# A change to a kernel

A Trainium2 kernel in raw Bass. Each change is traced through the code before it is run; then its result is given, and at the end why.

## The inputs

From the reference program:

~~~python
D_MODEL = 1024
BATCH = 1
SEQ = 512
DEPTH = 2
HEAD_DIM = 64
A_Q_HEADS = 8
A_KV_HEADS = 2
A_GROUP = A_Q_HEADS // A_KV_HEADS
WINDOW = 128
BLOCK = 128
B_HEADS = 8
A_WIDTH = A_Q_HEADS * HEAD_DIM
A_KV_WIDTH = A_KV_HEADS * HEAD_DIM
B_WIDTH = B_HEADS * HEAD_DIM
ATTN_WIDTH = A_WIDTH + B_WIDTH
ATTN_SPLITS = (A_WIDTH, A_KV_WIDTH, A_KV_WIDTH, B_WIDTH, B_WIDTH, B_WIDTH, B_HEADS, ATTN_WIDTH)
ATTN_IN = sum(ATTN_SPLITS)
REL_BUCKETS = 32
REL_MAX_EXACT = 16
REL_MAX_DIST = 128
LRU_WIDTH = D_MODEL
LRU_BLOCKS = 8
LRU_BLOCK_W = LRU_WIDTH // LRU_BLOCKS
CONV_WIDTH = 4
LRU_C = 8.0
N_ATTN_LAYERS = (DEPTH + 1) // 2
N_LRU_LAYERS = DEPTH // 2
EPS = 1e-6
NSA_HEADS = 8
NSA_GROUPS = 2
NSA_HPG = NSA_HEADS // NSA_GROUPS
CMP_LEN = 32
CMP_STRIDE = 16
CMP_HIDDEN = 256
SEL_BLK = 64
N_SEL = 16
WINDOW_2 = 512
DSA_HEADS = 8
DSA_KV_RANK = 128
IDX_HEADS = 8
IDX_DIM = 64
DSA_TOPK = 256
DIFF_HEADS = 8
DIFF_DIM = 64
D_FF = 4 * D_MODEL
NUM_BUCKETS = 32
MAX_DISTANCE = 128
def setup_inputs(seed=0):
    out = dict(first_inputs(seed))
    for name, value in second_inputs(seed + 1).items():
        if name != "x":
            out[name + "_2"] = value
    return out
def setup_inputs(seed=0):
    import zlib
    import numpy as np
    out = dict(_drawn_inputs(seed))
    spreads = {}
    factors = {'rel_bias': 8.0,
     'norm_g': 6.516,
     'ada_b': 2.855,
     'attn_sinks': 8.0,
     'attn_b_f': 3.394,
     'lru_conv_b': 4.838,
     'lru_b_a': 8.0,
     'lru_b_x': 8.0,
     'ada_b_2': 3.618,
     'nsa_pe_k_2': 8.0,
     'nsa_w1_k_2': 3.467,
     'nsa_w2_k_2': 3.543,
     'dsa_kv_norm_2': 8.0,
     'diff_subln_2': 8.0}
    for name, (base, spread) in spreads.items():
        noise = np.random.default_rng([zlib.crc32(name.encode()), seed]).standard_normal(out[name].shape)
        drawn = base * np.exp(spread * noise) if base else spread * noise
        out[name] = __import__('jax').numpy.asarray(drawn.astype(out[name].dtype))
    for name, factor in factors.items():
        out[name] = (out[name] * factor).astype(out[name].dtype)
    return out
~~~

## The kernel

This version passes the check below. Parts that the changes do not touch are left out, as marked.

~~~python
import math
from contextlib import ExitStack
import concourse.bass as bass
from concourse import mybir
F32 = mybir.dt.float32
F32R = mybir.dt.float32r
ALU = mybir.AluOpType
ACT = mybir.ActivationFunctionType
AX = mybir.AxisListType
P = 128
S = 512
D = 1024
NC = D // P
NT = S // P
HD = 64
BLK = 1024
NEG = -1e30
NSTREAM = 3
NADA = 2
N_BUCKET = 32
NCMP = (S - 32) // 16 + 1
TOPK = min(256, S // 4)
DSCALE = HD ** -0.5
ALPHA = 4 ** 0.25
LAMBDA_INIT = 0.8 - 0.6 * math.exp(-0.3)
LRU_C = 8.0
ARENA = 16384
A_Q = 0
A_AK, A_BK, A_VA, A_VB, A_GT, A_BA = 4096, 4608, 6656, 7168, 9216, 13312
A_BC = 15360
A_XR, A_LG, A_XC = 0, 4224, 8320
XRW = S + 3
A_KS, A_KW, A_VN, A_CKT, A_CKN, A_IQ, A_IK, A_KC2 = 4096, 4608, 5120, 6144, 6656, 7168, 9216, 9728
A_GI, A_M2, A_HID, A_PEN, A_KCT, A_VCN = 11776, 11904, 13312, 13568, 14720, 14752
A_QL, A_OL = 7168, 8192
M2_K, M2_V, M2_UK, M2_UV, M2W = 0, 256, 384, 896, 1408
A_DK, A_DV = 4096, 8192
A_OHB, A_OHC, A_TAB = 0, 384, 1376
OHW = 1400
A_U = 9216
BAND, CBAND = 384, 992
COLS = {}
# ... lines 43 to 48 left out
NCOL = _n
C_ID, C_ONE, C_TRI, C_MC = 0, 128, 256, 384
NCONST = 384 + NT * NCMP
def tile_plan():
# ... lines 53 to 60 left out
    t += [("lcore", "G", ("wa", 0)), ("lcore", "G", ("wx", 0))]
    t += [("o2", "T", ("out", i)) for i in range(8)]
    t += [("ev1", "T", ("gi", 0)), ("ev1", "T", ("ik", 0))] + [("ev1", "T", ("iq", i)) for i in range(4)]
    t += [("ev2", "T", ("kvl", 0))]
    t += [("ev2", "T", ("q", i)) for i in range(8)] + [("ev2", "T", ("ks", 0)), ("ev2", "T", ("kw", 0))]
    t += [("ev2", "T", ("vn", i)) for i in range(2)]
    t += [("ev2", "T", ("kc2", i)) for i in range(4)]
    t += [("o3", "T", ("out", i)) for i in range(8)]
    for q in range(4):
        t += [("m1", "T", ("up", i)) for i in range(8)] + [("m1", "T", ("down", i)) for i in range(8)]
# ... lines 71 to 76 left out
TILES = tile_plan()
NTILE = len(TILES)
PHASE = {}
for _t, (_ph, _, _) in enumerate(TILES):
    PHASE.setdefault(_ph, []).append(_t)
T_INDEX = {t: n for n, t in enumerate(t for t in range(NTILE) if TILES[t][1] == "T")}
N_WIDTH = {"vb": 512, "dv0": 512, "dv1": 512}
TURNED = ("va", "gi", "vn")
EVAC = {}
# ... lines 86 to 90 left out
EVAC_ACT, EVAC_DVE = _count["act"], _count["dve"]
NGROUP = 18
ADA_FIRST = 16
ADA_AT = {}
def _plan_ada():
    n = ADA_FIRST
    for phase in ("p1", "o1", "lin", "o2", "ev1", "o3", "m1"):
        for m, t in enumerate(PHASE[phase]):
            k = min(2 if phase == "p1" and m % 3 == 2 and n < 48 else 1, 8 * NGROUP - n)
            if k > 0:
                ADA_AT[t] = list(range(n, n + k))
                n += k
    assert n == 144
_plan_ada()
STAT_AFTER = {t for ph in ("o1", "o2", "o3", "m1", "o4", "m2") for t in PHASE[ph][-7:]}
FIN_AT = {}
# ... lines 107 to 137 left out
ATT = attention_plan()
STEP = [s for phase in ("swa", "fgt", "nsa", "dsa", "dif") for s in ATT[phase]]
LAG_TR, LAG_PV, LAG_OUT = 3, 5, 9
LAG_POST = LAG_OUT + 4
def program(nc, W, WC, WA, X, CV, CC, OH, M2, UB, UC, OUT):
    ctx = ExitStack()
    with ctx:
        def sb(name, shape, dt=F32):
            return ctx.enter_context(nc.sbuf_tensor(name, shape, dt))
        def sem(name):
            return ctx.enter_context(nc.semaphore(name))
# ... lines 149 to 151 left out
        h_hi_at = (nc.sbuf_base + 31) // 32 * 32
        hH = sb("h_hi", [P, NC * S], F32R)
        h_lo_at = (nc.sbuf_base + 31) // 32 * 32
        hL = sb("h_lo", [P, NC * S], F32R)
        wraw = sb("w_raw", [P, NSTREAM, BLK])
        wH = sb("w_hi", [P, NSTREAM, BLK], F32R)
        wL = sb("w_lo", [P, NSTREAM, BLK], F32R)
        biasB = sb("bias_near", [P, 16, 256])
        PT = sb("probs_t", [P, 2, NT, S])
        E = sb("logits", [P, 4, S])
# ... lines 162 to 176 left out
        bank = [ctx.enter_context(nc.psum_tensor(f"bank{i}", [P, S], F32)) for i in range(8)]
        LB, SB, TB, OB, AB = bank[0:2], bank[2:4], bank[4:6], (bank[6], bank[1]), bank[7]
        NB = bank[0:4]
        def score_bank(s):
            return (bank[2], bank[3], bank[7] if s["kind"] in ("cmp", "sel", "win", "dsa") else bank[0])[s["i"] % 3]
        t8 = PT[:, :, :, :].rearrange("p a b s -> p (a b) s")
# ... lines 183 to 185 left out
        def ar(at, *dims):
            n = 1
            for d in dims:
                n *= d
            v = slab[:, at:at + n]
            if len(dims) == 2:
                return v.rearrange("p (a b) -> p a b", a=dims[0])
            if len(dims) == 3:
                return v.rearrange("p (a b c) -> p a b c", a=dims[0], b=dims[1])
            return v
        def col(name, a=0, b=None):
            lo, hi = COLS[name]
            return cv[:, lo + a:lo + b if b is not None else hi]
        def cmp_in(kv):
            return t8[:, 4 + 2 * kv:6 + 2 * kv, :].rearrange("p a s -> p (a s)")[:, 0:16 * 2 * NCMP]
        def turned_at(s):
            if s["kind"] == "cmp":
                return ar(A_KC2, 1, S), s["m"] - 3
            if s["kind"] in ("sel", "win"):
                return PT[:, int(s["kind"] == "win"), :, :], s["m"] - 3
            return PT[:, s["m"] % 2, :, :], s["m"] - 2
        def cmp_weights(kv, k):
            if kv:
                return cmp_w2[:, 256 * k:256 * k + 256]
            if k < 8:
                return ar(A_IQ, 8, 256)[:, k, :]
            return E[:, :, :].rearrange("p a s -> p (a s)")[:, 256 * (k - 8):256 * (k - 8) + 256]
        def stage_rows(what):
            return 32 if what[0] == "gi" else P
        def stage(what):
            at = {"va": A_GT + 7 * S, "gi": A_CKN, "vn": A_KC2 + (2 + what[1]) * S}[what[0]]
            return ar(at, S)[0:stage_rows(what), :]
        Q = ar(A_Q, 8, S)
# ... lines 219 to 230 left out
        lo_done = sem("w_lo_done")
        tile_done = sem("tile_done")
        evac_act = sem("evac_act")
        evac_dve = sem("evac_dve")
# ... lines 235 to 240 left out
        c_tanh = sem("c_silu")
        dve_chain = sem("dve_chain")
        act_chain = sem("act_chain")
        bias_mm = sem("bias_mm")
        bias_evac = sem("bias_evac")
        bias_out = sem("bias_stored")
        biasA_in, biasB_in, biasC_in = sem("bias_swa_in"), sem("bias_near_in"), sem("bias_cmp_in")
        x_set = sem("x_set")
        n_sq, n_stat, n_var, n_root = sem("norm_sq"), sem("norm_stat"), sem("norm_var"), sem("norm_root")
        n_diag, n_bcast, n_t = sem("norm_diag"), sem("norm_bcast"), sem("norm_t")
        h_hi, h_lo = sem("h_hi_done"), sem("h_lo_done")
        sq_done, g_hi_s, g_lo_s = sem("relu_sq"), sem("g_hi_done"), sem("g_lo_done")
        f_z, f_nz, f_e, f_row = sem("f_z"), sem("f_neg_abs"), sem("f_exp"), sem("f_row")
        f_tr, f_tok = sem("f_transposed"), sem("f_tokens_done")
        nf_diag, nf_mm, nf_copy = sem("nf_diag"), sem("nf_mm"), sem("nf_copy")
        at_sc, at_max, at_pr, at_nm = sem("scores"), sem("row_max"), sem("probs"), sem("probs_scaled")
        at_tr, at_pt, at_pv, at_oe = sem("probs_turned"), sem("pt_copied"), sem("pv_done"), sem("out_copied")
        aux_mm, aux_ev = sem("aux_mm"), sem("aux_evac")
        ix_s, ix_r, ix_a = sem("index_scores"), sem("index_relu"), sem("index_added")
        gi_done = sem("gates_done")
        lat_ev, lat_sq, lat_st, lat_v, lat_r = (sem("lat_copied"), sem("lat_sq"), sem("lat_stat"),
                                                sem("lat_var"), sem("lat_root"))
        lat_t, lat_n, lat_tt, lat_done = sem("lat_turned"), sem("lat_token"), sem("lat_back"), sem("lat_done")
        b_add, c_mm = sem("cmp_in"), sem("cmp_mm_hidden")
        wk_in, wv_in = sem("cmp_wk_in"), sem("cmp_wv_in")
        hid_done, kc_mm, kc_done = sem("cmp_hidden"), sem("cmp_mm"), sem("cmp_done")
        l_conv, l_mm, l_sig, l_ixc, l_te, l_m, l_sq, l_y = (sem("lru_conv"), sem("lru_mm"), sem("lru_sig"),
                                                            sem("lru_ixc"), sem("lru_exp"), sem("lru_m"),
                                                            sem("lru_root"), sem("lru_y"))
        l_lam, l_lam2 = sem("lru_lam"), sem("lru_lam2")
        l_zero = sem("lru_zero")
        dl_p, dl_mm, dl_e, dl_done = sem("dlam_prod"), sem("dlam_sum"), sem("dlam_exp"), sem("dlam_done")
        d_sq, d_st, d_v, d_r, d_diag, d_bc, d_y = (sem("diff_sq"), sem("diff_stat"), sem("diff_var"),
                                                   sem("diff_root"), sem("diff_diag"), sem("diff_bcast"),
                                                   sem("diff_y"))
        out_s = sem("out_stored")
        X_SETS = {"o3": 1, "m1": 2, "o4": 3, "m2": 4}
        block = ctx.enter_context(nc.Block())
        H_ORDER = ["n0", "y1", "n1", "xc", "y2", "n2", "y3", "n3", "n4", "y4", "n5"]
        h_base = {name: 8 * n for n, name in enumerate(H_ORDER)}
        H_OF_PHASE = {"p1": "n0", "o1": "y1", "lin": "n1", "o2": "y2", "ev1": "n2", "o3": "y3", "m1": "n3",
                      "od": "n4", "o4": "y4", "m2": "n5"}
        @block.sync
        def _(sp):
            sp.dma_start(cv[:, :], CV).then_inc(consts_in, 16)
            sp.dma_start(cc[:, :], CC).then_inc(consts_in, 16)
            sp.dma_start(slab[0:34, 0:OHW], OH).then_inc(consts_in, 16)
            sp.dma_start(x[:, :, :], X.rearrange("p (c s) -> p c s", c=NC)).then_inc(x_in, 16)
            def ada_block(n):
                if n >= NADA:
                    sp.wait_ge(ada_used, n - NADA + 1)
                sp.dma_start(adaw[:, n % NADA, :], WA[n]).then_inc(ada_in[n % NADA], 16)
            def weight_block(t):
                if t >= NSTREAM:
                    sp.wait_ge(lo_done, t - NSTREAM + 1)
                sp.dma_start(wraw[:, t % NSTREAM, :], W[t]).then_inc(raw_in[t % NSTREAM], 16)
            def skew(U, at, step, pattern):
                return bass.AP(U.tensor, U.offset + at, [[step, 16]] + pattern)
            for n in range(4):
                ada_block(n)
            sp.wait_ge(bias_evac, 1)
            u = slab[0:24, A_U:A_U + BAND]
            sp.dma_start(UB, u.unsqueeze(1).to_broadcast([24, 16, BAND])).then_inc(bias_out, 16)
            sp.dma_start(UC, slab[0:24, A_U + BAND:A_U + BAND + CBAND]).then_inc(bias_out, 16)
            for n in range(4, ADA_FIRST):
                ada_block(n)
            for t in range(NTILE):
                weight_block(t)
                if 2 <= t < 10:
                    sp.wait_ge(bias_out, 32)
                    a = t - 2
                    at = slice(16 * a, 16 * a + 16)
                    band = 16 * BAND
                    sp.dma_start(biasA[at], skew(UB, P - 1 - 16 * a, BAND - 1,
                                                 [[band, 8], [1, 256]])).then_inc(biasA_in, 16)
                    sp.dma_start(biasB[at], skew(UB, 8 * band + P - 1 - 16 * a, BAND - 1,
                                                 [[band, 16], [1, 256]])).then_inc(biasB_in, 16)
                    for qb in range(NT):
                        sp.dma_start(biasC[at, :, qb, :], skew(UC, 8 * CBAND + 31 - 8 * qb - a, 62,
                                                               [[CBAND, 8], [1, NCMP]])).then_inc(biasC_in, 16)
                for n in ADA_AT.get(t, []):
                    ada_block(n)
                if t == PHASE["ev2"][6]:
                    sp.wait_ge(ix_a, 24)
                    sp.dma_start(ar(A_IQ, 2048), WC[0][:, 0:2048]).then_inc(wk_in, 16)
                    sp.dma_start(E[:, :, :].rearrange("p a s -> p (a s)"), WC[0][:, 2048:4096]).then_inc(wk_in, 16)
                if t == PHASE["o3"][0]:
                    sp.wait_ge(tile_done, t)
                    sp.dma_start(cmp_w2[:, :], WC[1]).then_inc(wv_in, 16)
                if t == PHASE["ev1"][1]:
                    sp.wait_ge(h_lo, h_base["n2"] + 8)
                    sp.dma_start(ar(A_M2, M2W), M2).then_inc(m2_in, 16)
            for c in range(NC):
                sp.wait_ge(h_hi, h_base["n5"] + 8 + c + 1)
                sp.dma_start(OUT[:, c, :], t8[:, c, :]).then_inc(out_s, 16)
            sp.wait_ge(out_s, 16 * NC)
        @block.gpsimd
        def _(pool):
            for t in range(NTILE):
                for name, phase in (("n3", "m1"), ("n4", "od"), ("n5", "m2")):
                    if t == min(PHASE[phase][0] + 2, NTILE):
                        for c in range(NC):
                            pool.wait_ge(h_hi, h_base[name] + c + 1)
                            nc.gpsimd.tensor_tensor(hL[:, c * S:(c + 1) * S], E[:, c % 4, :],
                                                    hH[:, c * S:(c + 1) * S].bitcast(F32),
                                                    ALU.subtract).then_inc(h_lo, 1)
                pool.wait_ge(hi_done, t + 1)
                s = t % NSTREAM
                nc.gpsimd.tensor_tensor(wL[:, s, :], wraw[:, s, :], wH[:, s, :].bitcast(F32),
                                        ALU.subtract).then_inc(lo_done, 1)
        @block.scalar
        def _(act):
            chain = [0]
            nexthi = [0]
            aux = [0]
            def link(ins):
                chain[0] += 1
                ins.then_inc(act_chain, 1)
                act.wait_ge(act_chain, chain[0])
            def ahead(upto):
                while nexthi[0] <= min(upto, NTILE - 1):
                    t = nexthi[0]
                    act.wait_ge(raw_in[t % NSTREAM], 16 * (t // NSTREAM + 1))
                    if t >= NSTREAM:
                        act.wait_ge(tile_done, t - NSTREAM + 1)
                    nc.scalar.activation(wH[:, t % NSTREAM, :], wraw[:, t % NSTREAM, :],
                                         ACT.Copy).then_inc(hi_done, 1)
                    nexthi[0] += 1
            def copy(out, in_, scale=1.0):
                return nc.scalar.activation(out, in_, ACT.Copy, scale=scale)
            def bias_build():
                act.wait_ge(bias_mm, 1)
                copy(slab[0:24, A_U:A_U + BAND], SB[0][0:24, 0:BAND])
                copy(slab[0:24, A_U + BAND:A_U + BAND + 496], SB[1][0:24, 0:496])
                copy(slab[0:24, A_U + BAND + 496:A_U + BAND + CBAND], TB[0][0:24, 0:496]).then_inc(bias_evac, 1)
            def norm(n, name, sets_x):
                if n == 0:
                    act.wait_ge(x_in, 16)
                    for c in range(NC):
                        square(c)
                else:
                    act.wait_ge(evac_dve, resid[0])
                    square(NC - 1)
                act.wait_ge(n_var, n + 1)
                nc.scalar.activation(rst[:, :], st[:, 0:4], ACT.Sqrt).then_inc(n_root, 1)
                for c in range(NC):
                    act.wait_ge(n_t, NC * n + c + 1)
                    if name is None:
                        nc.scalar.activation(t8[:, c, :], t8[:, c, :], ACT.Identity, bias=ncol[:, 1, c:c + 1],
                                             scale=ncol[:, 0, c:c + 1]).then_inc(h_hi, 1)
                        continue
                    if c >= 4:
                        act.wait_ge(h_lo, h_base[name] + c - 3)
                    link(nc.scalar.activation(E[:, c % 4, :], t8[:, c, :], ACT.Identity, bias=ncol[:, 1, c:c + 1],
                                              scale=ncol[:, 0, c:c + 1]))
                    copy(hH[:, c * S:(c + 1) * S], E[:, c % 4, :]).then_inc(h_hi, 1)
                if sets_x:
                    for c in range(NC):
                        ins = nc.scalar.activation(x[:, c, :], t8[:, c, :], ACT.Identity, bias=ncol[:, 3, c:c + 1],
                                                   scale=ncol[:, 2, c:c + 1])
                    sets[0] += 1
                    ins.then_inc(x_set, 1)
                    act.wait_ge(x_set, sets[0])
            sets = [0]
            def square(c):
                nc.scalar.activation(t8[:, c, :], x[:, c, :], ACT.Square).then_inc(n_sq, 1)
            resid = [0]
            def split_y():
                for c in range(NC):
                    copy(hH[:, c * S:(c + 1) * S], Q[:, c, :]).then_inc(h_hi, 1)
            up = [0]
            def up_hi():
                n = up[0]
                act.wait_ge(sq_done, n + 1)
                copy(gH[:, (n % 8) * S:(n % 8 + 1) * S], t8[:, 2 + n % 2, :]).then_inc(g_hi_s, 1)
                up[0] += 1
            ups = [0]
            def tiles(phase):
                for t in PHASE[phase]:
                    _, kind, what = TILES[t]
                    ahead(t + 2)
# ... lines 422 to 431 left out
                    if kind == "T":
                        act.wait_ge(tile_done, t + 1)
                        ps, i = LB[T_INDEX[t] % 2], what[1]
                        if name == "q":
# ... lines 436 to 453 left out
                        elif name == "lgate":
                            ins = nc.scalar.activation(ar(A_LG, 8, S)[:, i, :], ps[:, :], ACT.Silu)
                        elif name == "ik":
                            ins = copy(ar(A_IK, S), ps[:, :])
# ... lines 458 to 481 left out
                    elif kind == "N" and what[1] == what[2] - 1:
                        act.wait_ge(tile_done, t + 1)
                        for tb in range(NT):
                            ps = NB[tb]
# ... lines 486 to 510 left out
            def latent_act():
                act.wait_ge(evac_act, EVAC[PHASE["ev2"][0]][1])
                nc.scalar.activation(t8[:, 4, :], t8[:, 0, :], ACT.Square).then_inc(lat_sq, 1)
                link(nc.scalar.activation(t8[:, 5, :], t8[:, 0, :], ACT.Copy, scale=col("kvn")))
                act.wait_ge(lat_v, 1)
                nc.scalar.activation(rst[:, :], st[:, 0:4], ACT.Sqrt).then_inc(lat_r, 1)
            def latent_act2():
                act.wait_ge(lat_t, 1)
                act.wait_ge(lat_r, 1)
                for tb in range(NT):
                    ins = nc.scalar.activation(ar(A_CKN, NT, P)[:, tb, :], TB[0][:, tb * P:(tb + 1) * P],
                                               ACT.Copy, scale=rst[:, tb:tb + 1])
                ins.then_inc(lat_n, 1)
                act.wait_ge(lat_tt, 1)
                copy(ar(A_CKT, S), TB[1][:, :]).then_inc(lat_done, 1)
            def f_rows():
                act.wait_ge(f_tr, 1)
                copy(ftok[:, :, :], TB[0][:, 0:32].rearrange("p (t h) -> p t h", t=NT)).then_inc(f_tok, 1)
            def attend(phase):
                steps = ATT[phase]
                def exps(s):
                    act.wait_ge(at_max, s["i"] + 1)
                    if s["kind"] == "cmp":
                        e = E[:, s["i"] % 4, 0:s["nk"]]
                        nc.scalar.activation(e, e, ACT.Exp).then_inc(at_pr, 1)
                        return
                    i, n = s["i"] % 4, s["nk"] + (s["kind"] == "swa")
                    nc.scalar.activation(E[:, i, 0:n], E[:, i, 0:n], ACT.Exp, bias=nmx[:, i:i + 1],
                                         accum_out=rsum[:, i:i + 1]).then_inc(at_pr, 1)
# ... lines 540 to 553 left out
                def nf(h):
                    act.wait_ge(nf_mm, h + 1)
                    if h >= 1:
                        act.wait_ge(at_max, ATT["fgt"][4 * (h - 1)]["i"])
                    copy(ar(A_BA + 1024 * (h % 2), S), AB[:, :]).then_inc(nf_copy, 1)
                def aux_evac(dst, src):
                    aux[0] += 1
                    act.wait_ge(aux_mm, aux[0])
                    copy(dst, src).then_inc(aux_ev, 1)
# ... lines 563 to 595 left out
            nc.scalar.activation(k8[:, 1, :], k8[:, 0, :], ACT.Exp).then_inc(l_lam2, 1)
            t_g = PHASE["lcore"][0]
            ahead(t_g + 2)
            act.wait_ge(tile_done, t_g)
            for c in range(NC):
                act.wait_ge(l_conv, c + 1)
                copy(hH[:, c * S:(c + 1) * S], ar(A_XC, 8, S)[:, c, :]).then_inc(h_hi, 1)
            for c in range(NC):
                if c < NC - 1:
                    act.wait_ge(l_mm, 2 * c + 2)
                else:
                    act.wait_ge(tile_done, t_g + 2)
                nc.scalar.activation(t8[:, c, :], NB[2 * (c % 2)][:, :], ACT.Sigmoid, bias=col("ba", c, c + 1))
                if c >= 4:
# ... lines 610 to 622 left out
            for c in range(NC):
                act.wait_ge(l_y, c + 1)
                copy(hH[:, c * S:(c + 1) * S], ar(A_XC, 8, S)[:, c, :]).then_inc(h_hi, 1)
            tiles("o2")
            norm(2, "n2", True)
            tiles("ev1")
# ... lines 629 to 638 left out
            latent_act2()
            ahead(PHASE["o3"][0] + 1)
            for kv in range(2):
                act.wait_ge(c_mm, kv + 1)
# ... lines 643 to 653 left out
            split_y()
            tiles("o3")
            norm(3, "n3", True)
            tiles("m1")
# ... lines 658 to 668 left out
            for c in range(NC):
                act.wait_ge(d_y, c + 1)
                copy(hH[:, c * S:(c + 1) * S], Q[:, c, :]).then_inc(h_hi, 1)
            tiles("o4")
            norm(5, "n5", True)
# ... lines 674 to 676 left out
        def _(dve):
            V = nc.vector
            chain = [0]
            pending = []
            def link(ins):
                chain[0] += 1
                ins.then_inc(dve_chain, 1)
                dve.wait_ge(dve_chain, chain[0])
            def ada_bias():
                g = pending.pop()
                dve.wait_ge(ada_sum, g + 1)
                V.tensor_tensor(adac[:, 8 * g:8 * g + 8], AB[:, 0:8], col("adab", 8 * g, 8 * g + 8),
                                ALU.add).then_inc(ada_add, 1)
# ... lines 690 to 706 left out
            def ada_slot(t):
                if pending and t in after_fin:
                    ada_bias()
                for n in ADA_AT.get(t, []):
                    ada_block(n)
            after_fin = {t + 1 for t in FIN_AT}
            def sub(out, a, b):
                return V.tensor_tensor(out, a, b, ALU.subtract)
            def low(c, src):
                return sub(hL[:, c * S:(c + 1) * S], src, hH[:, c * S:(c + 1) * S].bitcast(F32))
            def acol(g):
                return adac[:, 8 * g:8 * g + 8]
            def cols(shift, scale, g, b, fg, fb):
                dve.wait_ge(ada_add, max(shift, scale) + 1)
                dve.wait_ge(consts_in, 48)
                link(V.scalar_tensor_tensor(ncol[:, 0, :], acol(scale), 1.0, g, ALU.add, ALU.mult))
                if b is None:
                    link(V.tensor_copy(ncol[:, 1, :], acol(shift)))
                else:
                    link(V.scalar_tensor_tensor(ncol[:, 1, :], acol(scale), 1.0, b, ALU.add, ALU.mult))
                    link(V.tensor_tensor(ncol[:, 1, :], ncol[:, 1, :], acol(shift), ALU.add))
                if fg is not None:
                    link(V.tensor_scalar(ncol[:, 2, :], fg, ALPHA, None, ALU.mult))
                    if fb is None:
                        link(V.memset(ncol[:, 3, :], 0.0))
                    else:
                        link(V.tensor_scalar(ncol[:, 3, :], fb, ALPHA, None, ALU.mult))
            def norm(n, name, eps, centred):
                dve.wait_ge(n_stat, n + 1)
                if not centred:
                    link(V.tensor_scalar(st[:, 8:12], TB[0][:, 0:4], 1.0 / D, eps, ALU.mult, ALU.add))
                else:
                    link(V.tensor_scalar(st[:, 4:8], TB[0][:, 4:8], 1.0 / D, None, ALU.mult))
                    link(V.tensor_tensor(st[:, 12:16], st[:, 4:8], st[:, 4:8], ALU.mult))
                    link(V.scalar_tensor_tensor(st[:, 16:20], TB[0][:, 0:4], 1.0 / D, st[:, 12:16], ALU.mult,
                                                ALU.subtract))
                    link(V.tensor_scalar(st[:, 8:12], st[:, 16:20], eps, None, ALU.add))
                V.reciprocal(st[:, 0:4], st[:, 8:12]).then_inc(n_var, 1)
                dve.wait_ge(n_root, n + 1)
                if centred:
                    link(V.tensor_tensor(st[:, 20:24], st[:, 4:8], rst[:, :], ALU.mult))
                for tb in range(NT):
                    ins = V.tensor_scalar(E[:, 0, tb * P:(tb + 1) * P], ident, rst[:, tb:tb + 1], None, ALU.mult)
                    if centred:
                        ins = V.tensor_scalar(E[:, 1, tb * P:(tb + 1) * P], ident, st[:, 20 + tb:21 + tb], None,
                                              ALU.mult)
                ins.then_inc(n_diag, 1)
                dve.wait_ge(n_bcast, n + 1)
                for c in range(NC + 1):
                    if c < NC:
                        if centred:
                            link(V.tensor_tensor(t8[:, c, :], x[:, c, :], SB[0][:, :], ALU.mult))
                            V.tensor_tensor(t8[:, c, :], t8[:, c, :], SB[1][:, :], ALU.subtract).then_inc(n_t, 1)
                        else:
                            V.tensor_tensor(t8[:, c, :], x[:, c, :], SB[0][:, :], ALU.mult).then_inc(n_t, 1)
                    if c > 0 and name is not None and not centred:
                        dve.wait_ge(h_hi, h_base[name] + c)
                        low(c - 1, E[:, (c - 1) % 4, :]).then_inc(h_lo, 1)
            def split_y(name):
                for c in range(NC):
                    dve.wait_ge(h_hi, h_base[name] + c + 1)
                    low(c, Q[:, c, :]).then_inc(h_lo, 1)
            up = [0, 0]
            def up_lo():
                n = up[1]
                dve.wait_ge(g_hi_s, n + 1)
                sub(gL[:, (n % 8) * S:(n % 8 + 1) * S], t8[:, 2 + n % 2, :],
                    gH[:, (n % 8) * S:(n % 8 + 1) * S].bitcast(F32)).then_inc(g_lo_s, 1)
                up[1] += 1
            def tiles(phase, gate=None, hook=None):
                for t in PHASE[phase]:
                    _, kind, what = TILES[t]
                    if what[0] == "down" and what[1] == 0:
                        up_lo()
                    ada_slot(t)
                    if kind == "T" and EVAC[t][0] == "dve":
                        c = what[1]
                        dve.wait_ge(tile_done, t + 1)
                        if phase in X_SETS:
                            dve.wait_ge(x_set, X_SETS[phase])
                        if EVAC[t][1] > 1:
                            dve.wait_ge(evac_dve, EVAC[t][1] - 1)
                        V.scalar_tensor_tensor(x[:, c, :], LB[T_INDEX[t] % 2][:, :], gate[:, c:c + 1], x[:, c, :],
                                               ALU.mult, ALU.add).then_inc(evac_dve, 1)
                    elif what[0] == "up":
                        n = up[0]
                        dve.wait_ge(evac_act, EVAC[t][1])
                        if n >= 2:
                            dve.wait_ge(g_lo_s, n - 1)
                        V.tensor_tensor(t8[:, 2 + n % 2, :], t8[:, n % 2, :], t8[:, n % 2, :],
                                        ALU.mult).then_inc(sq_done, 1)
                        up[0] += 1
                        if what[1] > 0:
                            up_lo()
                    elif hook:
                        hook(t, what)
                if pending and 8 * pending[0] + 7 in ADA_AT.get(t - 1, []):
                    ada_bias()
            def log1p_series(e, s, s2, p):
                link(V.tensor_scalar(s, e, 2.0, None, ALU.add))
                link(V.reciprocal(s2, s))
                link(V.tensor_tensor(s, s2, e, ALU.mult))
                link(V.tensor_tensor(s2, s, s, ALU.mult))
                link(V.tensor_scalar(p, s2, 1.0 / 15, None, ALU.mult))
                for k in (13, 11, 9, 7, 5, 3):
                    link(V.scalar_tensor_tensor(p, p, 1.0 / k, s2, ALU.add, ALU.mult))
                link(V.scalar_tensor_tensor(s, p, 1.0, s, ALU.add, ALU.mult))
            def f_rows():
                dve.wait_ge(evac_act, EVAC[[t for t in PHASE["p1"] if TILES[t][2][0] == "f"][0]][1])
                V.scalar_tensor_tensor(E[0:8, 0, :], frow[:, :], -1.0, frow[:, :], ALU.mult, ALU.min).then_inc(f_nz, 1)
                dve.wait_ge(f_e, 1)
                s, s2, p = E[0:8, 0, :], E[0:8, 2, :], E[0:8, 3, :]
                log1p_series(E[0:8, 1, :], s, s2, p)
                link(V.tensor_scalar(frow[:, :], frow[:, :], 0.0, None, ALU.min))
                link(V.scalar_tensor_tensor(s2, s, -2.0, frow[:, :], ALU.mult, ALU.add))
                link(V.memset(p, 1.0))
                V.tensor_tensor_scan(frow[:, :], p, s2, 0.0, ALU.mult, ALU.add).then_inc(f_row, 1)
            def attend(phase):
                steps = ATT[phase]
                def nf_diag_rows(h):
                    if h:
                        dve.wait_ge(nf_mm, h)
                    V.tensor_scalar(ar(A_AK, S)[0:8, :], frow[:, :], ident[0:8, h:h + 1], -1.0, ALU.mult,
                                    ALU.mult).then_inc(nf_diag, 1)
                def nf_masked(h):
                    dve.wait_ge(nf_copy, h + 1)
                    a = ar(A_BA + 1024 * (h % 2), NT, P)
                    b = ar(A_BA + 1024 * (h % 2) + S, NT, P)
                    link(V.tensor_tensor(b, a, tri.unsqueeze(1).to_broadcast([P, NT, P]), ALU.add))
                def mark(ins):
                    chain[0] += 1
                    ins.then_inc(dve_chain, 1)
                    return chain[0]
                def by_block(s):
                    return E[:, s["i"] % 4, 0:NT * NCMP].rearrange("p (q n) -> p q n", q=NT)
                def each(v):
                    return v.unsqueeze(2).to_broadcast([P, NT, NCMP])
# ... lines 844 to 881 left out
                def row_max(s, added):
                    i, nk = s["i"], s["nk"] + (s["kind"] == "swa")
                    if s["kind"] == "cmp":
                        V.tensor_tensor(by_block(s), by_block(s), each(st[:, 0:4]), ALU.subtract).then_inc(at_max, 1)
                        return
                    dve.wait_ge(dve_chain, added)
                    V.tensor_reduce(nmx[:, i % 4:i % 4 + 1], E[:, i % 4, 0:nk], AX.X, ALU.max,
                                    negate=True).then_inc(at_max, 1)
                def guard(s):
                    dve.wait_ge(at_pr, s["i"] + 1)
                    r = rsum[:, s["i"] % 4:s["i"] % 4 + 1]
                    if s["kind"] == "cmp":
                        link(V.tensor_reduce(st[:, 4:8], by_block(s), AX.X, ALU.add))
                        r = st[:, 4:8]
                    return mark(V.tensor_scalar(r, r, 1e-30, None, ALU.max))
# ... lines 897 to 972 left out
            link(V.memset(ar(A_XR, 8, XRW)[:, :, 0:3], 0.0))
            xr, xc = ar(A_XR, 8, XRW), ar(A_XC, 8, S)
            def conv(t, what):
                if what[0] != "xr":
                    return
                c = what[1]
                dve.wait_ge(evac_act, EVAC[t][1])
                link(V.tensor_scalar(xc[:, c, :], xr[:, c, 0:S], col("cw", c, c + 1), col("cb", c, c + 1), ALU.mult,
                                     ALU.add))
                for j in range(1, 4):
                    ins = V.scalar_tensor_tensor(xc[:, c, :], xr[:, c, j:j + S], col("cw", 8 * j + c, 8 * j + c + 1),
                                                 xc[:, c, :], ALU.mult, ALU.add)
                    if j < 3:
                        link(ins)
                ins.then_inc(l_conv, 1)
            tiles("lin", None, conv)
            V.scalar_tensor_tensor(k8[:, 0, :], col("lam"), -1.0, col("lam"), ALU.mult, ALU.min).then_inc(l_lam, 1)
            dve.wait_ge(l_lam2, 1)
            log1p_series(k8[:, 1, :], k8[:, 0, :], k8[:, 2, :], k8[:, 3, :])
            link(V.tensor_scalar(k8[:, 2, :], col("lam"), -1.0, 0.0, ALU.mult, ALU.max))
            link(V.scalar_tensor_tensor(k8[:, 3, :], k8[:, 0, :], 2.0, k8[:, 2, :], ALU.mult, ALU.add))
            link(V.tensor_scalar(k8[:, 4, :], k8[:, 3, :], LRU_C, None, ALU.mult))
            V.tensor_scalar(k8[:, 5, :], k8[:, 3, :], -LRU_C, None, ALU.mult).then_inc(l_lam, 1)
            for c in range(NC):
                dve.wait_ge(h_hi, h_base["xc"] + c + 1)
                low(c, xc[:, c, :]).then_inc(h_lo, 1)
            for c in range(NC):
                dve.wait_ge(l_sig, c + 1)
                V.tensor_tensor(xc[:, c, :], E[:, c % 4, :], xc[:, c, :], ALU.mult).then_inc(l_ixc, 1)
            a_ = ar(A_XR, 8, S)
            dve.wait_ge(l_ixc, NC)
            for c in range(NC):
                dve.wait_ge(l_te, c + 1)
                link(V.tensor_tensor(E[:, c % 4, :], a_[:, c, :], a_[:, c, :], ALU.mult))
                V.scalar_tensor_tensor(t8[:, c, :], E[:, c % 4, :], 1.0, t8[:, c, :], ALU.add, ALU.mult).then_inc(l_m, 1)
            for c in range(NC + 1):
                if c < NC:
                    dve.wait_ge(l_sq, c + 1)
                    link(V.tensor_tensor(t8[:, c, :], t8[:, c, :], xc[:, c, :], ALU.mult))
                    link(V.tensor_tensor_scan(xc[:, c, :], a_[:, c, :], t8[:, c, :], 0.0, ALU.mult, ALU.add))
                    V.tensor_tensor(xc[:, c, :], xc[:, c, :], ar(A_LG, 8, S)[:, c, :], ALU.mult).then_inc(l_y, 1)
                if c > 0:
                    dve.wait_ge(h_hi, h_base["y2"] + c)
                    low(c - 1, xc[:, c - 1, :]).then_inc(h_lo, 1)
            tiles("o2", acol(5))
            cols(6, 7, col("fg"), None, col("fg"), None)
            norm(2, "n2", 1e-6, False)
            link(V.tensor_scalar(acol(8), acol(8), 1.0, None, ALU.add))
            tiles("ev1")
            n = 0
            gi = ar(A_GI, NT, 32)
            dve.wait_ge(vt_ev, 2)
            for qb in range(1, NT):
                nk = P * (qb + 1)
                w = t8[:, qb, 0:nk]
                for j in range(8):
                    dve.wait_ge(ix_r, n + 1)
                    iw = gi[:, qb, 24 + j:25 + j]
                    if n:
                        dve.wait_ge(ix_a, n)
                    if j == 0:
                        ins = V.tensor_scalar(w, E[:, n % 4, 0:nk], iw, None, ALU.mult)
                    else:
                        ins = V.scalar_tensor_tensor(w, E[:, n % 4, 0:nk], iw, w, ALU.mult, ALU.add)
                    ins.then_inc(ix_a, 1)
                    n += 1
            dve.wait_ge(ix_a, n)
            def topk():
                for qb in range(1, NT):
                    nk = P * (qb + 1)
                    w = t8[:, qb, 0:nk]
                    link(V.tensor_tensor(w[:, nk - P:nk], w[:, nk - P:nk], tri, ALU.add))
                    for _ in range(TOPK // 8):
                        link(V.max(st[:, 8:16], w))
                        link(V.match_replace(w, st[:, 8:16], w, -3e38))
                    link(V.tensor_scalar(ar(A_PEN + (0, 0, 256, 640)[qb], nk), w, -2e38, NEG, ALU.is_gt, ALU.mult))
            def latent():
                dve.wait_ge(lat_st, 1)
                link(V.tensor_scalar(st[:, 16:20], TB[0][:, 0:4], 1.0 / P, 1e-5, ALU.mult, ALU.add))
                V.reciprocal(st[:, 0:4], st[:, 16:20]).then_inc(lat_v, 1)
            latent()
            topk()
            kc2 = ar(A_KC2, 4, S)
            dve.wait_ge(evac_act, EVAC[[t for t in PHASE["ev2"] if TILES[t][1] == "T"][-1]][1])
            dve.wait_ge(lat_t, 1)
            for kv in range(2):
# ... lines 1059 to 1072 left out
            split_y("y3")
            tiles("o3", acol(8))
            cols(9, 10, col("lng", 0, 8), col("lnb", 0, 8), col("lng", 0, 8), col("lnb", 0, 8))
            norm(3, "n3", 1e-5, True)
# ... lines 1077 to 1120 left out
        def _(pe):
# ... lines 1122 to 1124 left out
            def mm3(out, a, b, start, stop):
                mm(out, a[0], b[0], start=start, stop=False, skip_group_check=True)
                mm(out, a[0], b[1], start=False, stop=False, skip_group_check=True)
                return mm(out, a[1], b[0], start=False, stop=stop, skip_group_check=True)
            def weights(t, at, n):
                s = t % NSTREAM
                return wH[:, s, at:at + n], wL[:, s, at:at + n]
            def h(at, n):
                return hH[:, at:at + n], hL[:, at:at + n]
            def g(at, n):
                return gH[:, at:at + n], gL[:, at:at + n]
            def finish_ada(grp):
                pe.wait_ge(ada_used, 8 * grp + 8)
                if grp:
                    pe.wait_ge(ada_add, grp)
                for m in range(8):
                    ins = mm(AB[:, m:m + 1], acc[:, m * P:(m + 1) * P], ones[:, 0:1], start=True, stop=True)
                ins.then_inc(ada_sum, 1)
            def bank_free(t):
                n = T_INDEX[t]
                if n >= 2:
                    prev = TL[n - 2]
                    pe.wait_ge(evac_sem[EVAC[prev][0]], EVAC[prev][1])
            TL = list(T_INDEX)
            downs = [0]
            turns = [0]
            def tiles(phase):
                base = h_base.get(H_OF_PHASE.get(phase))
                first = True
                for t in PHASE[phase]:
                    _, kind, what = TILES[t]
                    pe.wait_ge(lo_done, t + 1)
                    if kind == "T":
# ... lines 1158 to 1162 left out
                        for k in range(NC):
                            if first and base is not None:
                                pe.wait_ge(h_lo, base + k + 1)
                            if what[0] == "down" and what[1] == 0:
                                pe.wait_ge(g_lo_s, 8 * (downs[0] - 1) + k + 1)
                            rhs = g(k * S, S) if what[0] == "down" else h(k * S, S)
                            ins = mm3(LB[T_INDEX[t] % 2][:, :], weights(t, k * P, P), rhs, k == 0, k == NC - 1)
                        ins.then_inc(tile_done, 1)
                    elif kind == "N":
                        name, b, nb = what
# ... lines 1173 to 1181 left out
                        for kk in range(per):
                            k = b * per + kk
                            for tb in range(NT):
                                ins = mm3(NB[tb][:, 0:n], h(k * S + tb * P, P), weights(t, kk * w, n), k == 0,
                                          k == NC - 1)
                        ins.then_inc(tile_done, 1)
                        if b == nb - 1:
                            nat[0] += 1
# ... lines 1190 to 1201 left out
                    if t in STAT_AFTER:
                        stats(phase not in ("o1", "o2"))
                    for grp in FIN_AT.get(t, []):
                        finish_ada(grp)
# ... lines 1206 to 1212 left out
            def stats(centred):
                c = stats_done[0] % NC
                stats_done[0] += 1
                pe.wait_ge(n_sq, stats_done[0])
                for tb in range(NT):
                    ins = mm(TB[0][:, tb:tb + 1], t8[:, c, tb * P:(tb + 1) * P], ones[:, 0:1],
                             start=(c == 0 and tb == 0), stop=False, skip_group_check=True)
                    if centred:
                        ins = mm(TB[0][:, 4 + tb:5 + tb], x[:, c, tb * P:(tb + 1) * P], ones[:, 0:1], start=False,
                                 stop=False, skip_group_check=True)
                return ins
            def norm(n, centred):
                for c in range(NC if n == 0 else 1):
                    ins = stats(centred)
                ins.then_inc(n_stat, 1)
                pe.wait_ge(n_diag, n + 1)
                ins = mm(SB[0][:, :], ones, E[:, 0, :], start=True, stop=True)
                if centred:
                    ins = mm(SB[1][:, :], ones, E[:, 1, :], start=True, stop=True)
                ins.then_inc(n_bcast, 1)
            def attend(phase):
# ... lines 1234 to 1307 left out
                def nf(hd):
                    pe.wait_ge(nf_diag, hd + 1)
                    if hd:
                        pe.wait_ge(nf_copy, hd)
                    mm(AB[:, :], ones[0:8, :], ar(A_AK, S)[0:8, :], start=True, stop=True).then_inc(nf_mm, 1)
                def aux_mm_(lhsT, rhs):
                    if aux[0]:
                        pe.wait_ge(aux_ev, aux[0])
                    aux[0] += 1
                    mm(LB[0][:, :], lhsT, rhs, start=True, stop=True).then_inc(aux_mm, 1)
                def q_latent(u):
                    b = HD * (u % 2)
                    aux_mm_(ar(A_M2, M2W)[b:b + HD, M2_UK + P * (u // 2):M2_UK + P * (u // 2) + P],
                            Q[b:b + HD, 4 + u // 2, :])
                def o_latent(u):
                    pe.wait_ge(at_oe, ATT["dsa"][4 * u]["g"] + 1)
                    aux_mm_(ar(A_M2, M2W)[:, M2_UV + P * (u // 2):M2_UV + P * (u // 2) + P],
                            ar(A_OL + S * (u % 2), S))
                if phase == "fgt":
                    pe.wait_ge(ada_add, len([k for k in FIN_AT if k <= PHASE["p1"][-1]]) + 2)
                    nf(0)
                for n in range(len(steps) + LAG_POST + 1):
# ... lines 1330 to 1359 left out
            pe.wait_ge(f_tok, 1)
            pe.wait_ge(evac_act, EVAC[PHASE["p1"][-1]][1])
            pe.wait_ge(vt_ev, 1)
            pe.wait_ge(nat_evac, nat[0])
# ... lines 1364 to 1368 left out
            tiles("lin")
            ta, tx = PHASE["lcore"]
            pe.wait_ge(lo_done, tx + 1)
            pe.wait_ge(evac_act, EVAC[PHASE["lin"][-1]][1])
            pe.wait_ge(n_t, 16)
            for c in range(NC):
                pe.wait_ge(h_lo, h_base["xc"] + c + 1)
                if c >= 2:
                    pe.wait_ge(l_sig, c - 1)
                for k, t in enumerate((ta, tx)):
                    ins = mm3(NB[2 * (c % 2) + k][:, :], weights(t, c * P, P), h(c * S, S), True, True)
                    ins.then_inc(l_mm if c < NC - 1 else tile_done, 1)
            pe.wait_ge(l_sig, NC)
            tiles("o2")
            norm(2, False)
            tiles("ev1")
# ... lines 1385 to 1404 left out
            ins.then_inc(lat_tt, 1)
            pe.wait_ge(evac_act, EVAC[PHASE["ev2"][-1]][1])
            for kv in range(2):
                pe.wait_ge(b_add, kv + 1)
# ... lines 1409 to 1434 left out
            pe.wait_ge(aux_ev, 16)
            tiles("o3")
            norm(3, True)
            tiles("m1")
# ... lines 1439 to 1460 left out
def bucket(dist):
    import numpy as np
    n = np.maximum(dist, 0)
    nf = np.maximum(n, 1).astype(np.float32)
    large = 16 + (np.log(nf / 16) / math.log(128 / 16) * 16).astype(np.int32)
    return np.where(n < 16, n, np.minimum(large, N_BUCKET - 1))
def constants():
    import numpy as np
    def onehot(dist):
        o = np.zeros((34, dist.size), np.float32)
        o[bucket(dist), np.arange(dist.size)] = 1
        o[32] = dist < 0
        o[33] = dist >= 128
        return o
# ... lines 1475 to 1483 left out
def layout(i):
# ... lines 1485 to 1488 left out
    w_in, e_in, o_in = i["attn_w_in"][0], i["ev_w_in_2"][0], i["od_w_in_2"][0]
    l_in = i["lru_w_in"][0]
    outs = {"o1": i["attn_w_out"][0][rows], "o2": i["lru_w_out"][0], "o3": i["ev_w_out_2"][0][rows],
            "o4": i["od_w_out_2"][0]}
    stacked = {"wa": i["lru_w_a"][0].reshape(D, P), "wx": i["lru_w_x"][0].reshape(D, P)}
    def block(mat, cols, k0=0):
        w = mat[:, cols]
        if w.shape[1] < P:
            w = np.concatenate([w, np.zeros((w.shape[0], P - w.shape[1]), w.dtype)], 1)
        n = BLK // w.shape[1]
        return w[k0 * P:(k0 + n) * P].reshape(n, P, -1).transpose(1, 0, 2).reshape(P, BLK)
# ... lines 1500 to 1537 left out
    W = np.stack(blocks)
    WC = np.stack([np.concatenate([block(i[name][0], r(256), 4 * n) for n in range(4)], 1)
# ... lines 1540 to 1543 left out
    WA = np.concatenate(ada)
    def feat(v):
        return v.reshape(-1, P).T
# ... lines 1547 to 1556 left out
    CV = np.zeros((P, NCOL), np.float32)
# ... lines 1558 to 1564 left out
    OH = np.concatenate([oh_band, oh_cmp, tab], 1)
# ... lines 1566 to 1570 left out
    X = i["x"][0].T.reshape(NC, P, S).transpose(1, 0, 2).reshape(P, -1)
    return [np.ascontiguousarray(a) for a in (W, WC, WA, X, CV, CC, OH, M2)]
def kernel(**inputs):
# ... lines 1574 to 1578 left out
    for name, a in zip(("W", "WC", "WA", "X", "CV", "CC", "OH", "M2"), layout({k: np.asarray(v) for k, v in inputs.items()})):
        arrays[f"in_{name}"] = a
        args.append(nc.dram_tensor(f"in_{name}", a.shape, mybir.dt.from_np(a.dtype), kind="ExternalInput").ap())
    args.append(nc.dram_tensor("bias_by_distance", (24, 16, BAND), F32, kind="Internal").ap())
    args.append(nc.dram_tensor("bias_of_compressed", (24, CBAND), F32, kind="Internal").ap())
    args.append(nc.dram_tensor("out", (P, NC, S), F32, kind="ExternalOutput").ap())
# ... lines 1585 to 1589 left out
~~~

## The check

Each version is built for the chip and then run in the instruction-level simulator with its race detector on. The run must end, and the outputs must be finite and agree with the reference within bounds. A version can fail by a data race, a semaphore race, a deadlock, NaN or inf, wrong values, a read of memory that it has not written, or a refusal by the build. The simulator fills memory that was never written with NaN and refuses most reads of bytes that still belong to an earlier tile. The race detector takes semaphore waits and drains, with what follows from them, as order. Queue order serves between TensorE's matmuls and transposes, except in the row-tile case below; on another engine it does not order a compute instruction's write after an earlier compute instruction's read, whatever the distance. It also counts as data races, when nothing orders them, two engines on one PSUM bank and 32-partition quadrant, reads included; two matmuls from different row tiles of one tiling mode into one bank and quadrant; and two Pool instructions in which different Q7 cores both read or both write the same 16 partitions, the cores being counted from each operand's start partition. A wait on an engine's compute instruction covers its earlier compute instructions. Most reads of SBUF or PSUM bytes last written under another tensor's name are refused, padding included.

## Change 1, to the kernel above

~~~diff
--- before.py
+++ after.py
@@ -324,8 +324,8 @@
                     sp.wait_ge(ix_a, 24)
                     sp.dma_start(ar(A_IQ, 2048), WC[0][:, 0:2048]).then_inc(wk_in, 16)
                     sp.dma_start(E[:, :, :].rearrange("p a s -> p (a s)"), WC[0][:, 2048:4096]).then_inc(wk_in, 16)
-                if t == PHASE["o3"][0]:
-                    sp.wait_ge(tile_done, t)
+                if t == PHASE["o3"][3]:
+                    sp.wait_ge(tile_done, PHASE["o3"][0])
                     sp.dma_start(cmp_w2[:, :], WC[1]).then_inc(wv_in, 16)
                 if t == PHASE["ev1"][1]:
                     sp.wait_ge(h_lo, h_base["n2"] + 8)
~~~

### Trace

1. The diff has one hunk, in the `block.sync` program.
   - The trigger for loading `cmp_w2` from `WC[1]` moves from `t == PHASE["o3"][0]` to `t == PHASE["o3"][3]`.
   - The wait becomes `sp.wait_ge(tile_done, PHASE["o3"][0])`.
   - It touches `cmp_w2`, `tile_done`, `wv_in` and the place of this DMA in the sync queue. Shape and increment (16) stay.

2. Is the wait weaker? Write T for `PHASE["o3"][0]`. Before, the wait was `tile_done >= t` with t = T. Now it is `tile_done >= T` again. The threshold is the same and the issue is only later, so the write to `cmp_w2` is no less ordered after earlier users of its bytes. No new race comes from the threshold.

3. What now stands in front of the DMA on the sync queue? Formerly, `weight_block(T)` and the ada blocks of earlier tiles. The ada blocks of T came ahead of it too, because `for n in ADA_AT.get(t, [])` precedes the `if`. Now `weight_block(T+1)`, `(T+2)`, `(T+3)` and the ada blocks of T+1, T+2, T+3 are also ahead. Each of their waits must be satisfiable without `cmp_w2`.

4. Do the weight waits block? `sp.wait_ge(lo_done, t - NSTREAM + 1)` asks T-1, T and T+1 for the three tiles. ACT runs `ahead(PHASE["o3"][0] + 1)` before the compression loop. By then it has issued the high copies of tiles T and T+1, which need `tile_done` T-2 and T-1, both inside ev2. Pool then raises `lo_done` to T+2. The largest need, T+1, is met before any o3 work, so the weight ring does not stop the queue.

5. Does o3 carry ada blocks? `_plan_ada` starts at n = 16 and gives one block per tile, with a second on every third p1 tile while n < 48. `ATTN_IN` is 512+128+128+512+512+512+8+1024 = 3336 columns, about 27 tiles of 128 by 1024. p1 thus gives roughly 35 blocks. With o1 at 8, lin about 16, o2 at 8 and ev1 at 6, n is about 89 on reaching o3, far below 144. The exact p1 list is left out, but no nearby count reaches 144 there. Each of o3's eight tiles therefore receives one block; call T's block N.

6. Sync's `ada_block(n)` runs `sp.wait_ge(ada_used, n - NADA + 1)`, with `NADA = 2`.
   - At T: block N needs `ada_used >= N-1`, meaning blocks through N-2 are used.
   - At T+1: block N+1 needs `ada_used >= N`, meaning block N-1 is used. That is the last ev1 tile's block, consumed in `tiles("ev1")` before the compression. Satisfied.
   - At T+2: block N+2 needs `ada_used >= N+1`, meaning block N, T's own block, is used.
   - At T+3: block N+3 needs N+2.

7. When is block N used? The DVE `tiles` loop calls `ada_slot(t)`, which runs `ada_block(n)` for `ADA_AT.get(t, [])`. The body of the DVE `ada_block` is left out, but sync's loads and this call pair by tile. Block N is reached at `ada_slot(T)` in `tiles("o3", acol(8))`. On the DVE queue that follows `split_y("y3")`, which waits on `h_hi` at `h_base["y3"] + c + 1`.

8. Can `split_y("y3")` finish without `cmp_w2`? Its `h_hi` counts come from ACT's `split_y()` ahead of `tiles("o3")`. That follows ACT's `act.wait_ge(c_mm, kv + 1)` for kv = 0 and 1. The kv = 1 hidden matmuls take their weights from `cmp_weights(1, k)`, which returns `cmp_w2[:, 256 * k:256 * k + 256]`. Their PE lines are partly left out. The only printed arrival signal for that buffer is `wv_in`, raised by the moved DMA.

9. Could the PE run kv = 1 without the DMA? `cmp_w2` is loaded nowhere else in the printed code, so the PE's read here likely waits on `wv_in`. The semaphore exists for that load alone.

10. The cycle closes. Sync stops at T+2 on `ada_used >= N+1`. DVE raises that count only in o3, after `h_hi` for y3. ACT raises y3 only after `c_mm >= 2`. PE raises `c_mm` to 2 only after `cmp_w2` arrives, and its DMA is queued at T+3 behind the stopped wait. Before the change the DMA sat ahead of T+1's and T+2's waits, so the cycle did not exist.

11. No schedule escapes this, since every link is queue order or a semaphore count. The forecast is a hang just after the key half of the compression, with no value or race fault met earlier. The remaining doubt is the left-out `ada_block` body and the PE's wait.

Verdict before the run: it deadlocks (chance of passing: 4 in 100).

### Result

The version deadlocked.

~~~text
DeadlockException: Deadlock detected!
simulate(): machine quiescent with 33 timeline(s) still parked — deadlock:
  core 0 I-1105: parked on SemWait { wait: SyncWait { sync_type: semaphore, id: 108, ant_name: Some("w_hi_done"), wait_mode: sem_ge_imm, wait_value: Some(87), wait_reg: None }, receive_overhead_ns: 35 }
  core 0 I-12769: parked on SemWait { wait: SyncWait { sync_type: semaphore, id: 176, ant_name: Some("cmp_wv_in"), wait_mode: sem_ge_imm, wait_value: Some(16), wait_reg: None }, receive_overhead_ns: 12 }
  core 0 I-2543: parked on SemWait { wait: SyncWait { sync_type: semaphore, id: 174, ant_name: Some("cmp_mm_hidden"), wait_mode: sem_ge_imm, wait_value: Some(2), wait_reg: None }, receive_overhead_ns: 8 }
[cut]
~~~

## Trying a fix

Step 10 found it: `cmp_wv_in` never reaches 16, so `cmp_mm_hidden` never reaches 2; `w_hi_done` 87 starves behind them. The message is cut. The load must precede T+2's ada wait; `PHASE["o3"][1]` is the latest tile whose waits all clear, keeping it deferred.

~~~diff
--- before.py
+++ after.py
@@ -325,5 +325,5 @@
                     sp.dma_start(ar(A_IQ, 2048), WC[0][:, 0:2048]).then_inc(wk_in, 16)
                     sp.dma_start(E[:, :, :].rearrange("p a s -> p (a s)"), WC[0][:, 2048:4096]).then_inc(wk_in, 16)
-                if t == PHASE["o3"][3]:
+                if t == PHASE["o3"][1]:
                     sp.wait_ge(tile_done, PHASE["o3"][0])
                     sp.dma_start(cmp_w2[:, :], WC[1]).then_inc(wv_in, 16)
~~~

At T+1 the weight wait needs `lo_done` T-1 and the ada wait needs only the last ev1 block used; both come before the compression. The `tile_done` threshold is unchanged, so the overwrite of `cmp_w2` stays ordered. The remaining risk is the left-out DVE `ada_block`, if it raises `ada_used` later than its slot in ev1, but the later ada waits are as in the passing version. Chance of passing: 94 in 100.

The patched version passed the check.

The run confirms that the cycle is gone and that nothing else fails; it was not run on a chip. The patch cures the fault without adding a wait. It gives up two of the three tiles of deferral, so that only tile T+1's weight and ada blocks are newly ahead of the load. That the waits clear there rests partly on the left-out `ada_block` body. By the printed waits, a load at T+2 between `weight_block(t)` and its ada loop would also do, untested.

## Why change 1 failed

An in-order queue must not wait for work that needs, directly or through other engines, a load queued behind that wait. The rule comes from Sync issuing in program order while `ada_block(n)` waits for an earlier block's use. Before the change the load sat after block 89, ahead of every ada wait that needs o3 work. On a chip the same semaphores would also never be met; the Trainium skill's page on hangs names unsatisfiable waits as a cause (not run).

The trace in hindsight. The forecast was right. Steps 6 to 10 decided it. With 27 p1 tiles, the count in step 5 recounts to exactly 35 blocks in p1, and the first o3 block is 89. Step 4's `lo_done` of T+2 is 86 with T = 84, which agrees with the wait for 87.

Steps 7 and 9 rested on left-out lines: the DVE `ada_block` body and PE's wait on `wv_in`. The message supports the second. Its printed part does not show Sync's own wait, so `ada_used` as its stopping point remains a deduction, which the patched version's pass supports.

To carry over. When a DMA is moved later in an in-order issuing queue, list every wait it now stands behind, including ring-buffer waits of other streams, and check that none needs work that depends on the moved load, directly or through other engines.
